# Two transformer layers with short convolution, block attention, memory attention and SwiGLU

A Trainium2 kernel in Tile, and a series of changes to it. Each change is traced through the code, then its result is given.

The kernel sends 256 tokens of width 1024 through two layers, splitting the fp32 operands of its projections into a high and a low F32R part so that the tensor engine can form near-fp32 products in PSUM. `Feed` walks one long weight plan: `load_to` keeps `RAWS` raw chunks ahead of the splits, ScalarE writes the high parts and VectorE the low parts. Hooks keyed by load index issue other work, among it the DMAs that build sums of weight quarters in DRAM tiles for the seven-product FFN groups. `Side` steps generator jobs between matmuls on a modelled `Clock`, which decides only the order in which instructions are written. Recorded tile accesses and slot counts order the engines against each other.

## The inputs

The reference program's inputs, by name, type and shape:

~~~text
x: float32 [1, 256, 1024]
mem: float32 [1, 256, 1024]
positions: int32 [1, 256]
norm_mix: float32 [2, 1024]
norm_mem: float32 [2, 1024]
norm_memkv: float32 [2, 1024]
norm_ffn: float32 [2, 1024]
norm_final: float32 [1024]
conv_w_in: float32 [1, 1024, 3072]
conv_w: float32 [1, 3, 1024]
conv_w_out: float32 [1, 1024, 1024]
kv_norm: float32 [1024]
w_kv: float32 [1024, 2048]
moba_w_q: float32 [1, 1024, 1024]
moba_w_o: float32 [1, 1024, 1024]
mem_w_q: float32 [2, 1024, 1024]
mem_w_kv: float32 [2, 1024, 2048]
mem_w_o: float32 [2, 1024, 1024]
ffn_w_gu: float32 [2, 1024, 5632]
ffn_w_down: float32 [2, 2816, 1024]
~~~

## The kernel

This version passes the check below. Parts that the changes do not touch are left out, as marked.

~~~python
import math
from contextlib import ExitStack
import numpy as np
import concourse.bass as bass
import concourse.tile as tile
from concourse import mybir
from concourse._compat import with_exitstack
from concourse.masks import make_identity
F32 = mybir.dt.float32
F32R = mybir.dt.float32r
BF16 = mybir.dt.bfloat16
I32 = mybir.dt.int32
AF = mybir.ActivationFunctionType
OP = mybir.AluOpType
AX = mybir.AxisListType
P = 128
D = 1024
KD = D // P
T = 256
NH = 8
MH = 4
ROT = 32
HR = ROT // 2
DFF = 2816
NP = DFF // 256
EPS = 1e-6
MASKED = -1e30
LAG = 3
ROW_PAIRS = 2
RAWS = 5
WBUFS = 10
HALVES = 8
PAIRS = 4
SLACK = 100
COLD = 5000
HOLD = 300
AMPLE = 2
WARM = 13
SPARE = 1500
LATER = 2000
BANKWISE = 5
GROUPS = ((8,), (3, 6, 8))
SUMS_AT = {
    (0, 8): (44, 47, 51, 55, 59, 62, 63, 64, 65, 65, 66, 66, 70, 71, 76, 77),
    (1, 3): (80, 82, 166, 166, 84, 86, 166, 166, 93, 94, 96, 98, 109, 110, 112, 114),
    (1, 6): (128, 130, 133, 136, 139, 142, 145, 148, 151, 153, 156, 159, 162, 165, 168, 171),
    (1, 8): (174, 176, 179, 182, 185, 188, 191, 194, 197, 199, 202, 205, 206, 207, 208, 209),
}
class Rows:
    def __init__(self, key, layer=None):
        self.key, self.layer = key, layer
# ... lines 52 to 61 left out
def weight_plan():
    conv_w_in, conv_w_out, w_kv, moba_w_q, moba_w_o, mem_w_q, mem_w_kv, mem_w_o, ffn_w_gu, ffn_w_down = (
        Rows(key) for key in ("conv_w_in", "conv_w_out", "w_kv", "moba_w_q", "moba_w_o", "mem_w_q", "mem_w_kv",
                              "mem_w_o", "ffn_w_gu", "ffn_w_down"))
    def row_plan(name, w, c0, gain=None, pieces=1, halves=1):
        return [dict(name=f"{name}_{k}", src=w[k * P:(k + 1) * P, c0:c0 + D], a=1, b=D,
                     gain=None if gain is None else (gain, k), pieces=pieces if k < 2 else 1,
                     halves=halves) for k in range(KD)]
    def col_plan(name, w, c0):
        return [dict(name=f"{name}_{g}", src=w[g * 512:(g + 1) * 512, c0:c0 + T], a=4, b=T, gain=None, pieces=1,
                     halves=2) for g in range(2)]
    def pair_plan(name, w, c0):
        return [dict(name=f"{name}_{g}", a=2, b=2 * T, gain=None, pieces=1, halves=1,
                     src=[w[g * 256:(g + 1) * 256, c:c + T] for c in (c0, DFF + c0)]) for g in range(4)]
    def ffn_steps():
        steps = []
        for jp in range(NP):
            steps.append(("gu", jp))
            if ROW_PAIRS <= jp < NP - LAG + ROW_PAIRS:
                steps.append(("down", jp - ROW_PAIRS))
        return steps, list(range(NP - LAG, NP))
    SEVEN = ("B11", "down0", "B21", "T1", "T4", "T2", "down1", "B22", "T3")
    QUARTER = {"B11": (0, 0), "B12": (0, 1), "B21": (1, 0), "B22": (1, 1)}
# ... lines 85 to 107 left out
    def ffn_plan(l):
        steps, last = ffn_steps()
        plan = []
        for kind, jp in steps + [("down", jp) for jp in last]:
            if kind == "gu" and jp in GROUPS[l]:
                plan += seven_plan(l, jp)
            elif kind == "gu" and jp - 1 in GROUPS[l] or kind == "down" and \
                    any(jp + ROW_PAIRS - g in (0, 1) for g in GROUPS[l]):
                pass
            elif kind == "gu" and jp < ROW_PAIRS:
                plan += pair_plan(f"wr{l}_{jp}", ffn_w_gu[l], jp * T)
            elif kind == "gu":
                plan += col_plan(f"wg{l}_{jp}", ffn_w_gu[l], jp * T)
                plan += col_plan(f"wu{l}_{jp}", ffn_w_gu[l], DFF + jp * T)
            else:
                plan += down_plan(l, jp)
        return plan
    def q_plan(l):
        return [it for jp in range(4) for it in col_plan(f"mq{l}_{jp}", mem_w_q[l], jp * T)]
    plan = row_plan("memk0", mem_w_kv[0], 0, "memkv0", pieces=2, halves=2)
    plan[0].update(cuts=(0, T, 3 * T, D))
    for jp in range(4):
        for i, name in ((1, "wc"), (2, "wu"), (0, "wb")):
            plan += col_plan(f"{name}_{jp}", conv_w_in[0], i * D + jp * T)
    plan += row_plan("cout", conv_w_out[0], 0) + row_plan("memv0", mem_w_kv[0], D, "memkv0")
    plan += q_plan(0) + row_plan("mo0", mem_w_o[0], 0)
    plan += ffn_plan(0)
    plan += row_plan("k1", w_kv, 0, "kv") + row_plan("q1", moba_w_q[0], 0, "mix1") + row_plan("v1", w_kv, D, "kv")
    plan += row_plan("memk1", mem_w_kv[1], 0, "memkv1", halves=2) + row_plan("o1", moba_w_o[0], 0)
    plan += row_plan("memv1", mem_w_kv[1], D, "memkv1")
    plan += q_plan(1) + row_plan("mo1", mem_w_o[1], 0)
    plan += ffn_plan(1)
    chunks = []
    for it in plan:
        if "src" in it:
            it["chunk"] = len(chunks)
            chunks.append(it["src"] if isinstance(it["src"], list) else [it["src"]])
    where = {c[0]: n for n, c in enumerate(chunks) if len(c) == 1}
    quarters = {}
# ... lines 147 to 156 left out
class Clock:
    COST = {"act": (50, 0.875), "dve": (67, 1.04), "pool": (460, 0.0)}
    def __init__(self):
        self.free = dict(pe=1300.0, act=0.0, dve=0.0, pool=0.0, dma=0.0)
        self.writes = {}
        self.last = 0.0
        self.table = None
    @property
    def now(self):
        return self.free["pe"]
    @staticmethod
    def span(ap):
        if ap.space == bass.MemoryType.PSUM:
            return ap.tensor.name, 0, 0
        return ap.tensor.name, ap.offset, ap.offset + sum(st * (n - 1) for st, n in ap.ap[1:])
    def ready(self, ap):
        name, a, b = self.span(ap)
        return max((t for c, d, t in self.writes.get(name, ()) if c <= b and a <= d), default=0.0)
    def note(self, engine, ns, outs, ins, latency=140):
        if engine == "pe" and self.now < COLD:
            ns *= 2
        start = max([self.free[engine]] + [self.ready(i) for i in ins])
        self.free[engine] = start + ns
        self.last = start + ns + latency
        for o in outs:
            name, a, b = self.span(o)
            kept = [w for w in self.writes.get(name, ()) if not (a <= w[0] and w[1] <= b)]
            self.writes[name] = kept + [(a, b, self.last)]
class Timed:
    def __init__(self, clock, name, engine):
        self.clock, self.name, self.engine = clock, name, engine
    def __getattr__(self, op):
        call = getattr(self.engine, op)
        def issue(out, *args, **kw):
            extra = [kw[k] for k in ("accum_out",) if kw.get(k) is not None]
            ins = [a for a in list(args) + list(kw.values()) if isinstance(a, bass.AP)]
            fixed, each = self.clock.COST[self.name]
# ... lines 194 to 203 left out
class Side:
    def __init__(self, clock, **free):
        self.clock = clock
        self.open = []
        self.free = {kind: [0.0] * n for kind, n in free.items()}
        self.feed = None
    def start(self, gen):
        item = [0.0, gen, False, False, False]
        self.open.append(item)
        self.step(item, self.clock.last)
        return item
    def step(self, item, last=0.0):
        if item[3]:
            return
        item[3] = True
        try:
            self.clock.last = last
            pause = next(item[1])
            item[0] = self.clock.last if pause is None else self.clock.now + pause
            item[4] = pause == 0
        except StopIteration:
            item[2] = True
            self.open.remove(item)
        item[3] = False
    def poll(self):
        for item in sorted(self.open, key=lambda i: i[0]):
            if not item[2] and item[0] <= self.clock.now:
                self.step(item)
        soon = any(self.clock.now <= i[0] <= self.clock.now + HOLD for i in self.open)
        self.feed.pump(soon)
    def others(self, item=None):
        for other in list(self.open):
            if other is not item and not other[2]:
                self.step(other)
    def finish(self, item):
        while not item[2]:
            self.step(item)
            if not item[2] and item[4]:
                self.others(item)
    def hold(self, kind):
        free = self.free[kind]
        seen = None
        while not free or min(free) > self.clock.now != seen:
            seen = self.clock.now if free else None
            yield 0 if not free else min(free) - self.clock.now
        free.remove(min(free))
    def grab(self, kind):
        free = self.free[kind]
        while not free:
            self.others()
        free.remove(min(free))
    def give(self, kind):
        self.free[kind].append(self.clock.last)
class Feed:
    def __init__(self, clock, items, load, high, low):
        self.clock, self.items, self.load, self.high, self.low = clock, items, load, high, low
        self.loaded = self.highs = self.lows = self.taken = self.freed = 0
        self.raw, self.ready = {}, {}
        self.emptied = 0.0
        self.hooks = {}
        self.limit = 5
    def load_to(self, n):
        while self.loaded < min(n, self.limit, len(self.items)):
            for hook in self.hooks.pop(self.loaded, ()):
                hook()
            self.raw[self.loaded] = self.load(self.items[self.loaded])
            self.loaded += 1
    def next_high(self):
# ... lines 272 to 276 left out
        self.highs += 1
    def next_low(self):
        n = self.lows
        self.low(self.items[n], self.raw.pop(n), *self.ready[n])
        self.lows += 1
        self.emptied = self.clock.last
        self.load_to(self.lows + RAWS)
# ... lines 284 to 294 left out
    def split_next(self):
        self.next_high()
        self.next_low()
    def take(self, name):
        n = self.taken
        assert self.items[n]["name"] == name, (name, self.items[n]["name"])
        self.taken += 1
        while self.highs <= n:
            self.next_high()
        while self.lows <= n:
            self.next_low()
        return self.ready.pop(n)
    def free(self, n=1):
        self.freed += n
class Act:
    def __init__(self, side, units):
        self.side, self.units, self.jobs = side, units, {}
    def parts(self, k, c=slice(None)):
        return [self.units[k // 4][:, k % 4, r, c] for r in range(2)]
    def need(self, k, halves=(0, 1)):
        for h in halves:
            for key in ((h, k // 4), (h, ("head", k // 2))):
                while key in self.jobs:
                    for job in self.jobs.pop(key):
                        self.side.finish(job)
    def add_job(self, h, g, job):
        self.jobs.setdefault((h, g), []).append(job)
@with_exitstack
# ... lines 323 to 326 left out
):
    nc = tc.nc
    inv_freq = [float(np.float32(500000.0 ** (-2.0 * i / ROT))) for i in range(HR)]
    const = ctx.enter_context(tc.tile_pool(name="const", bufs=1))
    raws = ctx.enter_context(tc.tile_pool(name="raws", bufs=RAWS))
    wts = ctx.enter_context(tc.tile_pool(name="wts", bufs=WBUFS))
    acts = ctx.enter_context(tc.tile_pool(name="acts", bufs=8))
    halves = ctx.enter_context(tc.tile_pool(name="halves", bufs=HALVES))
    gains = ctx.enter_context(tc.tile_pool(name="gains", bufs=1))
    small = ctx.enter_context(tc.tile_pool(name="small", bufs=4))
    pairs = ctx.enter_context(tc.tile_pool(name="pairs", bufs=PAIRS))
    feat = ctx.enter_context(tc.tile_pool(name="feat", bufs=2))
    aside = ctx.enter_context(tc.tile_pool(name="aside", bufs=1, space=bass.MemoryType.DRAM))
    ps_acc = ctx.enter_context(tc.tile_pool(name="ps_acc", bufs=4, space=bass.MemoryType.PSUM))
    ps_gu = ctx.enter_context(tc.tile_pool(name="ps_gu", bufs=2, space=bass.MemoryType.PSUM))
    ps_tp = ctx.enter_context(tc.tile_pool(name="ps_tp", bufs=2, space=bass.MemoryType.PSUM))
# ... lines 343 to 347 left out
    def acc_tile(name):
        return ps_acc.tile([P, 512], F32, tag="acc", name=name)
    def gu_tile(name):
        return ps_gu.tile([P, 2, T], F32, tag="gu", name=name)
    def tp_tile(name):
        return ps_tp.tile([P, 4, P], F32, tag="tp", name=name)
# ... lines 354 to 356 left out
    def held_half(name, shape=(P, 512)):
        return halves.tile(list(shape), F32, tag="half", name=name)
    def new_act(name):
        return Act(side, [acts.tile([P, 4, 2, T], F32R, tag="unit", name=f"{name}_{g}") for g in range(2)])
    def arrived(ap):
        seen = None
        while clock.ready(ap) > clock.now != seen:
            seen = clock.now
            yield 200
    def unit_f32(name, shape):
        return acts.tile(shape, F32, tag="unit", name=name)
    def tok(h):
        return slice(h * P, (h + 1) * P)
    def bank(b):
        return slice(b * 512, (b + 1) * 512)
    def mm(o, l, r, start, stop, ns):
        nc.tensor.matmul(o, l, r, start=start, stop=stop)
        clock.note("pe", ns, [o], [l, r], 200)
# ... lines 375 to 377 left out
    def mm3(o, a, b, start, stop):
# ... lines 379 to 383 left out
        mm(o, a[0], b[0], False, stop, ns)
    def load(dst, src, queue=None, rows=True, freed=0.0):
        (queue or nc.sync).dma_start(dst, src)
        clock.free["dma"] = max(clock.free["dma"], clock.now + 1100, freed + 1100)
        clock.note("dma", (1.55 if rows else 1.9) * math.prod(dst.shape[1:]), [dst], [], 900)
    def load_chunk(it):
        raw = raws.tile([P, it["a"], it["b"]], F32, tag="raw", name=f"raw_{it['name']}")
# ... lines 391 to 399 left out
        return raw
    def split(hi, lo, src):
        scalar.copy(hi, src)
        vector.tensor_sub(lo, src, hi)
    def chunk_pieces(it):
        if "cuts" in it:
            return [slice(a, b) for a, b in zip(it["cuts"], it["cuts"][1:])]
        n = it["b"] // it["pieces"]
        return [slice(i * n, (i + 1) * n) for i in range(it["pieces"])]
    def split_high(it, raw):
        hi = wts.tile([P, it["a"], it["b"]], F32R, tag="hi", name=f"hi_{it['name']}")
        lo = wts.tile([P, it["a"], it["b"]], F32R, tag="lo", name=f"lo_{it['name']}")
        for c in chunk_pieces(it):
            if it["gain"] is None:
                scalar.copy(hi[:, :, c], raw[:, :, c])
            elif "cuts" in it:
                scalar.activation(hi[:, 0, c], {0: first_raw, 3 * T: last_raw}.get(c.start, raw[:, 0, c]), AF.Copy, scale=first_gain)
            else:
                scalar.activation(hi[:, :, c], raw[:, :, c], AF.Copy, scale=gain_col(*it["gain"]))
        return hi, lo
    def split_low(it, raw, hi, lo):
        for c in chunk_pieces(it):
            if it["gain"] is None:
                vector.tensor_sub(lo[:, :, c], raw[:, :, c], hi[:, :, c])
            elif "cuts" in it:
                vector.scalar_tensor_tensor(lo[:, 0, c], {0: first_raw, 3 * T: last_raw}.get(c.start, raw[:, 0, c]), first_gain,
                                            hi[:, 0, c], op0=OP.mult, op1=OP.subtract)
            else:
                vector.scalar_tensor_tensor(lo[:, :, c], raw[:, :, c], gain_col(*it["gain"]), hi[:, :, c],
                                            op0=OP.mult, op1=OP.subtract)
    weight_sums = {}
    def sum_steps(l, jp):
        for name in ("T1", "T2", "T3", "T4"):
            for i in range(2):
                weight_sums[l, jp, name, i] = aside.tile([P, 2, 2 * T], F32, name=f"{name}_{l}_{jp}_{i}")
        def step(name, source, i, add):
            dst = weight_sums[l, jp, name, i]
            if source[0] == "T":
                src = weight_sums[l, jp, source, i]
            else:
                n = quarters[l, jp, source, i]
                src = chunks[n * P:(n + 1) * P].rearrange("p (a n) -> p a n", a=2)
            def run():
                clock.free["dma"] = max(clock.free["dma"], clock.now)
                if add:
                    nc.gpsimd.dma_start(dst, src, accum_op=OP.add, max_dma_last_dim=2048)
                else:
                    nc.sync.dma_start(dst, src)
                clock.note("dma", 3300 if add else 1460, [], [])
            return run
        order = (("T1", "B11", False), ("T3", "B12", False), ("T1", "B12", True), ("T3", "B22", True),
                 ("T2", "T1", False), ("T2", "B22", True), ("T4", "T2", False), ("T4", "B21", True))
        return [step(name, source, i, add) for name, source, add in order for i in range(2)]
    plan, _, quarters, ffn_steps = weight_plan()
    feed = side.feed = Feed(clock, plan, load_chunk, split_high, split_low)
    def mm_rows(acc, act, k, h, w, b, start, stop):
        act.need(k, (h,))
        mm3(acc, act.parts(k, tok(h)), [r[:, 0, bank(b)] for r in w], start, stop)
        side.poll()
    def mm_cols(acc, act, w, j, part, ks=range(KD), last=1):
        for k in ks:
            act.need(k)
# ... lines 462 to 468 left out
            side.poll()
    def col_sum(acc, t):
        scalar.copy(t, acc[:, 1, :])
        yield
        vector.tensor_add(t, t, acc[:, 0, :])
        yield
    STRAIGHT = [(0, k, b) for k in range(KD) for b in range(2)] + \
# ... lines 476 to 482 left out
    def proj_rows(act, name, done, order=STRAIGHT):
        chunks, accs = {}, {}
        for h, k, b in order:
            if (h, b) not in accs:
                accs[h, b] = acc_tile(f"acc_{name}_{h}_{b}")
            if k not in chunks:
                chunks[k] = feed.take(f"{name}_{k}")
            if h == 1 and b == 1:
                feed.free()
            mm_rows(accs[h, b], act, k, h, chunks[k], b, k == 0, k == KD - 1)
            if k == KD - 1:
                done(h, b, accs[h, b])
    def turn_parts(src, dst, h, g, gain=None):
        yield from side.hold("tp")
        pt = tp_tile("pt_h")
# ... lines 498 to 509 left out
        yield from split_steps(dst.units[g][:, :, 0, tok(h)], dst.units[g][:, :, 1, tok(h)], pt,
                               "tp" if gain is None else "half")
    def split_steps(hi, lo, pt, kind="tp"):
        scalar.copy(hi, pt)
        yield
        vector.tensor_sub(lo, pt, hi)
        side.give(kind)
        yield
    def square_half(src, ss, b):
        junk = small.tile([P, 512], BF16, tag="junk", name="junk", bufs=2)
        scalar.activation(junk[:, :src.shape[1]], src, AF.Square, accum_out=ss[:, b:b + 1])
    def rstd_from(ss, rs):
        part = small.tile([P, 1], F32, tag="msp", name="msp")
        vector.tensor_scalar(part, ss[:, 0:1], 1.0 / D, EPS, op0=OP.mult, op1=OP.add)
        ms = small.tile([P, 1], F32, tag="ms", name="ms")
        vector.tensor_scalar(ms, ss[:, 1:2], 1.0 / D, part, op0=OP.mult, op1=OP.add)
        pool.tensor_tensor(rs, ms, neg_half, op=OP.pow)
    def load_gain(vec, name):
        g = gains.tile([P, D], F32, tag="gain", name=name)
        load(g, bass.AP(tensor=vec.tensor, offset=vec.offset, ap=[[0, P], [1, D]]))
        return g
    def keep(dst, acc, scale, b):
        if b == 0:
            scalar.activation(dst, acc, AF.Copy, scale=scale)
        else:
            vector.tensor_scalar(dst, acc, scale, None, op0=OP.mult)
    ident = const.tile([P, P], F32, name="ident")
    make_identity(nc, ident)
    neg_half = const.tile([P, 1], F32, name="neg_half")
    nc.gpsimd.memset(neg_half, -0.5)
    ones = const.tile([P, P], F32, name="ones")
    nc.gpsimd.memset(ones, 1.0)
    m_rs = const.tile([P, 2], F32, name="m_rs")
    m_rsb = const.tile([P, T], F32, name="m_rsb")
    GAINS = ("memkv0", "memkv1", "mem0", "mem1", "kv", "mix1", "mix0")
    g_cols = const.tile([P, len(GAINS) * KD], F32, name="g_cols")
    def gain_col(name, k):
        i = GAINS.index(name) * KD + k
        return g_cols[:, i:i + 1]
# ... lines 549 to 554 left out
    def unit_pair(act, i):
        u = act.units[i // 2][:, 2 * (i % 2):2 * (i % 2) + 2]
        return u[:, :, 0, :], u[:, :, 1, :]
    x_sb = const.tile([P, 2, D], F32, name="x_sb")
    stats, rstd = {}, {}
    def squares(h, b):
        if b == 0:
            stats[h] = small.tile([P, 2], F32, tag="ss", name="ss")
        square_half(x_sb[:, h, bank(b)], stats[h], b)
        if b == 1:
            yield
            rstd[h] = small.tile([P, 1], F32, tag="rs", name="rs")
            rstd_from(stats[h], rstd[h])
            yield
    class Turned:
        def __init__(self, name, src, gain):
            self.name, self.src, self.gain, self.raw = name, src, gain, []
        def load(self, which):
            self.raw += turned_tiles(self.src, f"{self.name}_raw", which)
        def start(self):
            self.act = new_act(self.name)
            self.rsb = None
            side.start(self.factors())
            for i, t in enumerate(self.raw):
                self.act.add_job(0, ("head", i), side.start(self.turn(i, t)))
        def factors(self):
# ... lines 581 to 584 left out
            rsb = gains.tile([P, T], F32, tag="gain", name="x_rsb")
            yield from rows_factor([rstd[h] for h in range(2)], rsb, "pb_x")
            self.rsb = rsb
        def turn(self, i, t):
            yield from arrived(t)
            for k in range(2):
                scalar.activation(t[:, k, :], t[:, k, :], AF.Copy, scale=gain_col(self.gain, 2 * i + k))
            yield
            while self.rsb is None:
                yield 0
            vector.tensor_mul(t, t, self.rsb[:, None, :].to_broadcast([P, 2, T]))
            yield
            yield from split_steps(*unit_pair(self.act, i), t, "half")
    in_mix = Turned("mix0", xT, "mix0")
    rstd_job = []
    def load_x(h):
        for b in range(2):
            load(x_sb[:, h, bank(b)], x[0, tok(h), bank(b)])
    for i in range(2):
        feed.hooks[4 + i] = [lambda i=i: load_x(i)]
        feed.hooks[7 + i] = [lambda i=i: in_mix.load((2 * i, 2 * i + 1))]
    feed.hooks[18] = [lambda: rstd_job.append(side.start(start_rstd()))]
    mT0 = new_act("mT0")
    gained = 2 * T + len(GAINS) * KD
    first_tile = unit_f32("first", [P, gained + 2 * T])
    load(first_tile[:, :gained], first)
    last_raw, second_mem = first_tile[:, gained:gained + T], first_tile[:, gained + T:]
    first_mem, first_raw, first_gains = (first_tile[:, c] for c in (slice(0, T), slice(T, 2 * T), slice(2 * T, gained)))
    first_gain = first_gains[:, :1]
    warm = acc_tile("warm")
    blank = small.tile([P, 512], BF16, tag="junk", name="blank", bufs=2)
    nc.vector.memset(blank, 1.0)
    spot = small.tile([P, 1], F32, tag="sq", name="spot")
# ... lines 618 to 648 left out
    def rows_factor(rs, dst, name):
        yield from side.hold("tp")
        pb = tp_tile(name)
        for h in range(2):
            diag = small.tile([P, P], F32, tag="diag", name="diag", bufs=1)
            vector.tensor_scalar(diag, ident, rs[h], None, op0=OP.mult)
            yield
            mm(pb[:, h, :], ones, diag, True, True, 218)
            yield
        vector.tensor_copy(dst, pb[:, :2, :].rearrange("p a b -> p (a b)"))
        side.give("tp")
    def start_rstd():
# ... lines 661 to 666 left out
        for h in range(2):
            ss = small.tile([P, 2], F32, tag="ss", name="ss")
            for b in range(2):
                yield from arrived(rows[h, b])
                square_half(rows[h, b], ss, b)
                side.give("half")
                yield
            rstd_from(ss, m_rs[:, h:h + 1])
            yield
        yield 2000
        yield from rows_factor([m_rs[:, h:h + 1] for h in range(2)], m_rsb, "pb_rs")
    def mem_keys(name, mT, wait, scaled=True):
        kT = Act(side, [])
        accs = [acc_tile(f"acc_{name}_{b}") for b in range(4)]
        def bank_done(b):
            yield wait[b]
            u, j0 = kT.units[b // 2], 2 * (b % 2)
            if not scaled:
                acc = accs[b].rearrange("p (a t) -> p a t", a=2)
                scalar.copy(u[:, j0:j0 + 2, 0, :], acc)
                yield
                vector.tensor_sub(u[:, j0:j0 + 2, 1, :], acc, u[:, j0:j0 + 2, 0, :])
                return
            yield from side.hold("half")
            k_sb = held_half("k_sb", (P, 2, T))
            vector.tensor_mul(k_sb, accs[b].rearrange("p (a t) -> p a t", a=2),
                                 m_rsb[:, None, :].to_broadcast([P, 2, T]))
            yield
            scalar.copy(u[:, j0:j0 + 2, 0, :], k_sb)
            yield
            vector.tensor_sub(u[:, j0:j0 + 2, 1, :], k_sb, u[:, j0:j0 + 2, 0, :])
            side.give("half")
        def step(k, w, j, passes=((0, 0), (0, 1), (1, 0))):
            acc = accs[j // 2][:, (j % 2) * T:(j % 2 + 1) * T]
            mT.need(k)
            x = mT.parts(k)
            for a, b in passes:
                mm(acc, w[a][:, 0, j * P:(j + 1) * P], x[b], k == a == b == 0 and j % 2 == 0,
                   k == KD - 1 and a == 1 and j % 2 == 1, 0.4167 * T + 2)
                side.poll()
        for k in range(KD - 2):
            w = feed.take(f"{name}_{k}")
            if k == 0:
                for js in ((0, 1), (2, 3, 4, 5), (6, 7)):
                    for one in ((0, 0), (0, 1)):
                        for j in js:
                            step(k, w, j, (one,))
                for j in range(KD):
                    step(k, w, j, ((1, 0),))
                feed.free()
                continue
            if not scaled and k < 4:
                for ones in (((0, 0), (0, 1)), ((1, 0),)):
                    for j in range(KD):
                        step(k, w, j, ones)
                feed.free()
                continue
            for j in range(KD):
                if j == KD - 1:
                    feed.free()
                step(k, w, j)
        ws = [feed.take(f"{name}_{k}") for k in (KD - 2, KD - 1)]
        for b in range(4):
            for i in range(2):
                for j in (2 * b, 2 * b + 1):
                    step(KD - 2 + i, ws[i], j)
            if b % 2 == 0:
                kT.units.append(acts.tile([P, 4, 2, T], F32R, tag="unit", name=f"{name}_u{b // 2}"))
            kT.add_job(b % 2, b // 2, side.start(bank_done(b)))
        feed.free(2)
        return kT
    def mem_values(name, mT):
        vs = [acts.tile([P, 2, D], F32R, tag="unit", name=f"{name}_{h}") for h in range(2)]
        def keep_parts(h, b, acc):
            hi, lo = (vs[h][:, r, bank(b)] for r in range(2))
            scalar.activation(hi, acc, AF.Copy, scale=m_rs[:, h:h + 1])
            yield
            vector.scalar_tensor_tensor(lo, acc, m_rs[:, h:h + 1], hi, op0=OP.mult, op1=OP.subtract)
        jobs = []
        proj_rows(mT, name, lambda h, b, acc: jobs.append(side.start(keep_parts(h, b, acc))))
        return vs, jobs
    class Plain:
        def __init__(self, name, gain=None):
            self.act = None
            self.name, self.gain = name, gain
        def fill(self, h, b):
            if self.act is None:
                self.act = new_act(self.name)
            def run():
                yield
                yield from turn_parts(x_sb[:, h, bank(b)], self.act, h, b, self.gain)
                yield from squares(h, b)
            self.act.add_job(h, b, side.start(run()))
    class Normed:
        def __init__(self, name, vec):
            self.act = None
            self.name, self.vec = name, vec
        def load_gain(self):
            self.gain = load_gain(self.vec, f"g_{self.name}")
        def fill(self, h, b):
            if self.act is None:
                self.act = new_act(self.name)
            if b == 0:
                self.first = side.start(self.square_first(h))
            else:
                job = side.start(self.run(h, self.first))
                for g in range(2):
                    self.act.add_job(h, g, job)
        def square_first(self, h):
            yield
            yield from squares(h, 0)
        def run(self, h, first):
            yield
            side.finish(first)
            yield from squares(h, 1)
            for g in range(2):
                yield from side.hold("half")
                hn = held_half("hn")
                vector.scalar_tensor_tensor(hn, x_sb[:, h, bank(g)], rstd[h], self.gain[:, bank(g)],
                                               op0=OP.mult, op1=OP.mult)
                self.act.add_job(h, g, side.start(self.turn(hn, h, g)))
        def turn(self, hn, h, g):
            yield
            yield from turn_parts(hn, self.act, h, g)
            side.give("half")
    def residual(into):
        def done(h, b, acc):
            xs = x_sb[:, h, bank(b)]
            vector.tensor_add(xs, xs, acc)
            into.fill(h, b)
        return done
    cs = const.tile([P, 2, 2, ROT], F32, name="cs")
    causal = const.tile([P, P], F32, name="causal")
    cw = const.tile([P, 3 * KD], F32, name="cw")
# ... lines 801 to 805 left out
    def angles():
        freq = const.tile([P, HR], F32, name="freq")
        for i in range(HR):
            nc.gpsimd.memset(freq[:, i:i + 1], inv_freq[i])
        pos_i = const.tile([P, 2], I32, name="pos_i")
# ... lines 811 to 813 left out
        pos_f = const.tile([P, 2], F32, name="pos_f")
        vector.tensor_copy(pos_f, pos_i)
        ang = const.tile([P, 2, HR], F32, name="ang")
        for h in range(2):
            vector.tensor_scalar(ang[:, h, :], freq, pos_f[:, h:h + 1], None, op0=OP.mult)
        turns = const.tile([P, 2, HR], F32, name="turns")
# ... lines 820 to 832 left out
        cosang = const.tile([P, 2, HR], F32, name="cosang")
# ... lines 834 to 839 left out
        yield
    feed.hooks[14] = [tables]
    feed.limit = len(plan)
    feed.load_to(feed.lows + RAWS)
    memk0 = mem_keys("memk0", mT0, (1, 3000, 6000, 9000), False)
    mem_aside = [aside.tile([P, 4, 2, T], F32, name=f"mem_aside_{g}") for g in range(2)]
    def put_aside(k):
        return lambda: nc.sync.dma_start(mem_aside[k // 4][:, k % 4], mT0.units[k // 4][:, k % 4].bitcast(F32))
    for k in range(KD):
        feed.hooks[36 + k] = [put_aside(k)]
    for l in range(2):
        for jp in GROUPS[l]:
            for at, step in zip(SUMS_AT[l, jp], sum_steps(l, jp)):
                feed.hooks.setdefault(at, []).append(step)
    def short_conv(act, into):
        yT = new_act("yT")
        def gate_sum(acc, c):
            yield from col_sum(acc, c)
            side.give("gu")
        def conv(j, acc, pieces, jobs):
            z, u = pieces
            yield from col_sum(acc, u)
# ... lines 862 to 872 left out
        def out_gate(j, acc, pieces, jobs):
            b = feat.tile([P, T], F32, tag="f2", name="b_sb")
# ... lines 875 to 884 left out
        for jp in range(4):
# ... lines 886 to 890 left out
            for jj in range(2):
                j = 2 * jp + jj
                pieces = [feat.tile([P, T], F32, tag=f"f{i}", name=f"conv{i}") for i in range(2)]
# ... lines 894 to 914 left out
    def softmax(s, p, scale, minus, give=True):
        mx = small.tile([P, 2], F32, tag="mx", name="mx")
        vector.tensor_reduce(mx, s, axis=AX.X, op=OP.max)
        nb = small.tile([P, 2], F32, tag="nb", name="nb")
# ... lines 919 to 923 left out
        sums = small.tile([P, 2], F32, tag="sums", name="sums")
# ... lines 925 to 931 left out
        ri = small.tile([P, 2], F32, tag="ri", name="ri")
# ... lines 933 to 936 left out
    def mem_attention(l, kT, values, src, into):
# ... lines 938 to 940 left out
        sc = small.tile([P, 2, 2], F32, tag="sc", name="sc", bufs=1)
# ... lines 942 to 946 left out
        def q_part(acc, q, dt):
            t = feat.tile([P, T], F32, tag=f"f{dt}", name="q_sb")
# ... lines 949 to 953 left out
        def attend(n, q, q_jobs):
# ... lines 955 to 981 left out
            pT = pairs.tile([P, 2, 2, T], F32R, tag="pair", name="pT")
# ... lines 983 to 998 left out
        for jp in range(4):
            w = [feed.take(f"mq{l}_{jp}_{g}") for g in range(2)]
            side.grab("pair")
            q = pairs.tile([P, 2, 2, T], F32R, tag="pair", name="q")
# ... lines 1003 to 1016 left out
    def swiglu(l, src, done, fine_end=False, at_end=None):
        act = src.act
        guT = Act(side, [])
        def unit_of(j):
            if j // 4 == len(guT.units):
                guT.units.append(acts.tile([P, 4, 2, T], F32R, tag="unit", name=f"guT{l}_{j // 4}"))
# ... lines 1023 to 1030 left out
        def silu(src):
            sg = feat.tile([P, T], F32, tag="f0", name="sg")
            scalar.activation(sg, src, AF.Silu)
            return sg
        def times(sg, up):
            gg = feat.tile([P, T], F32, tag="f1", name="gg")
# ... lines 1037 to 1039 left out
        rows_acc = {}
        def gate_up_rows(jp, h, ks):
            if ks[0] == 0:
                rows_acc[jp, h] = acc_tile(f"rows{l}_{jp}_{h}")
            both, w = rows_acc[jp, h], rows_w[jp]
            for k in ks:
                act.need(k, (h,))
                if k // 2 == len(w):
                    w.append(feed.take(f"wr{l}_{jp}_{k // 2}"))
                if h == 1 and k % 2 == 1:
                    feed.free()
                mm3(both, act.parts(k, tok(h)), [r[:, k % 2, :] for r in w[k // 2]], k == 0, k == KD - 1)
                side.poll()
            if ks[-1] == KD - 1:
                guT.add_job(h, jp // 2, side.start(turn_rows(jp, h, both)))
        def turn_rows(jp, h, both):
            u, j0 = unit_of(2 * jp)
            sg = silu(both[:, :T])
# ... lines 1058 to 1066 left out
        def gate_up(jp, w, jj):
            u, j = unit_of(2 * jp + jj)
            pieces = [feat.tile([P, T], F32, tag=f"f{i}", name=f"gu_sb{i}") for i in range(2)]
# ... lines 1070 to 1086 left out
        def gate_steps(gu, g):
# ... lines 1088 to 1090 left out
            yield
        def up_steps(gu, pieces, gate, hi, lo):
            yield from col_sum(gu, pieces[1])
            side.give("gu")
# ... lines 1095 to 1102 left out
        def token_sums():
            quarter = {}
            for h in range(2):
                for g in range(2):
                    yield from side.hold("half")
                    quarter[h, g] = held_half("quarter", (P, 4, P))
                    u = act.units[g][:, :, :, tok(h)]
                    vector.tensor_add(quarter[h, g], u[:, :, 0], u[:, :, 1])
                    yield
            a11, a12, a21, a22 = (quarter[h, g] for h in range(2) for g in range(2))
            made = {}
            for name in ("S1", "S3", "S2", "S4"):
                yield from side.hold("half")
                made[name] = held_half(name, (P, 4, P))
                a, b = {"S1": (a21, a22), "S3": (a21, a11), "S2": (a22, made.get("S3")),
                        "S4": (a12, made.get("S2"))}[name]
                vector.tensor_sub(made[name], a, b)
                yield
            for _ in range(4):
                side.give("half")
            for name, t in made.items():
                yield from side.hold("pair")
                sums_t[name] = pairs.tile([P, 4, 2, P], F32R, tag="pair", name=name)
                yield from split_steps(sums_t[name][:, :, 0], sums_t[name][:, :, 1], t, "half")
        sums_t = {}
        def seven(jp):
# ... lines 1129 to 1226 left out
            EVICT = {"B11": b11, "B21": b21, "T1": t1, "T3": t3, "T2": t2, "B22": b22, "T4": t4}
# ... lines 1228 to 1250 left out
        def down(jp, w, h, b, acc=None, c=(0, 512), first=0, end=NP - 1):
            for i in range(2):
                k = 2 * jp + i
                guT.need(k, (h,))
                mm3(accs[h][b][:, c[0]:c[1]] if acc is None else acc, guT.parts(k, tok(h)),
                    [r[:, 0, b * 512 + c[0]:b * 512 + c[1]] for r in w[i]],
                    k == 2 * first, k == 2 * end + 1)
                side.poll()
        every = range(KD)
        for jp, h, ks in ((0, 0, every), (1, 0, every[:2]), (0, 1, every), (1, 0, every[2:]), (1, 1, every)):
            gate_up_rows(jp, h, ks)
        accs = [[acc_tile(f"ff{l}_{h}_{b}") for b in range(2)] for h in range(2)]
        steps, last = ffn_steps()
        sums_job = [side.start(token_sums())]
        for jp in range(ROW_PAIRS, NP):
            if jp in GROUPS[l]:
                seven(jp)
            if jp in GROUPS[l] or jp - 1 in GROUPS[l]:
                continue
            w = gu_w(jp)
            n = jp - ROW_PAIRS
            gate_up(jp, w, 0)
            wd = down_w(n) if ("down", n) in steps else None
# ... lines 1274 to 1312 left out
    def moba(src, into):
# ... lines 1314 to 1319 left out
        def turned(dst, key):
            def turn(h, b, acc, r):
# ... lines 1322 to 1324 left out
                t = small.tile([P, 2, 4, ROT], F32, tag="rope", name="rope", bufs=1)
# ... lines 1326 to 1342 left out
            def done(h, b, acc):
                turning[key, h, b] = side.start(turn(h, b, acc, half_tile("r")))
# ... lines 1345 to 1389 left out
        def mem_bank(g):
            mT1.units.append(acts.tile([P, 4, 2, T], F32R, tag="unit", name=f"mT1_{g}"))
            nc.gpsimd.dma_start(mT1.units[g], mem_aside[g])
        mem_bank(0)
        oT = new_act("oT_moba")
        def attend_all():
            yield 1500
            for h in range(2):
                for hp in range(4):
                    attending[h, hp] = side.start(attend(h, hp, oT))
                    yield 4000
        every = side.start(attend_all())
        v_jobs = {}
        def keep_v(h, b, acc):
            keep(v_sb[:, h, bank(b)], acc, rstd[h], b)
            v_jobs[h, b] = True
        proj_rows(act, "v1", keep_v)
        mem_bank(1)
        memk1 = mem_keys("memk1", mT1, (1, 1, 3000, 6000))
        side.finish(every)
        for job in attending.values():
            side.finish(job)
        proj_rows(oT, "o1", residual(into))
        return memk1, mT1
    fin = {}
    def finish(h, b, acc, c=(0, 512)):
        g = fin["gain"]
        cols = slice(b * 512 + c[0], b * 512 + c[1])
        own = slice(c[0], c[1])
        end = cols.stop == D
        xs = x_sb[:, h, cols]
        vector.tensor_add(xs, xs, acc)
        junk = small.tile([P, 512], BF16, tag="junk", name="junk", bufs=2)
        sq = small.tile([P, 1], F32, tag="sq", name="sq")
        if c[0] == 0:
            fin[b] = half_tile(f"y{b}")
        y = fin[b]
        if end:
            vector.scalar_tensor_tensor(junk[:, own], xs, 1.0 / D, xs, op0=OP.mult, op1=OP.mult, accum_out=sq)
            rs = small.tile([P, 1], F32, tag="rs", name="rs")
            ms = small.tile([P, 1], F32, tag="ms", name="ms")
            vector.tensor_add(ms, sq, fin["ms"])
            pool.tensor_tensor(rs, ms, neg_half, op=OP.pow)
            vector.tensor_mul(y[:, own], xs, g[:, cols])
            for i, (n, c, queue) in enumerate(((1, 0, nc.sync), (0, 0, nc.scalar), (1, T, nc.sync), (0, T, nc.scalar))):
                part = fin[n][:, c:c + T]
                if i == 1:
                    scalar.activation(part, part, AF.Copy, scale=rs)
                else:
                    vector.tensor_scalar(part, part, rs, None, op0=OP.mult)
                queue.dma_start(out[0, tok(h), n * 512 + c:n * 512 + c + T], part)
            return
        scalar.activation(junk[:, own], xs, AF.Square, scale=D ** -0.5, accum_out=sq)
        ms = small.tile([P, 1], F32, tag="ms", name="ms")
        vector.tensor_scalar(ms, sq, EPS if b == 0 else fin["ms"], None, op0=OP.add)
        fin["ms"] = ms
        vector.tensor_mul(y[:, own], xs, g[:, cols])
# ... lines 1447 to 1459 left out
    def columns(*vecs):
        return np.concatenate([v.reshape(-1, P) for v in vecs]).T
    def pairs(m):
        return m.T.reshape(KD // 2, 2, P, T).transpose(0, 2, 1, 3).reshape(KD // 2 * P, 2 * T)
# ... lines 1464 to 1475 left out
_INS = ["x", "mem", "positions", "norm_ffn", "norm_final", "xT", "memT", "first", "second", "chunks", "conv_wT"]
def kernel(**inputs):
# ... lines 1478 to 1482 left out
    for name in _INS:
        a = np.ascontiguousarray(inputs[name])
        arrays[f"in_{name}_dram"] = a
        args.append(nc.dram_tensor(f"in_{name}_dram", a.shape, mybir.dt.from_np(a.dtype), kind="ExternalInput").ap())
    args.append(nc.dram_tensor("out_dram", (1, T, D), F32, kind="ExternalOutput").ap())
# ... lines 1488 to 1492 left out
~~~

## The check

Each version is built for the chip and then run in the instruction-level simulator with its race detector on. The run must end, and the outputs must be finite and agree with the reference within bounds. A version can fail by a data race (a PSUM bank conflict among them), a semaphore race, a deadlock, NaN or inf, wrong values, a read of memory that it has not written, or a refusal by the build. The simulator fills memory that was never written with NaN and refuses most reads of bytes that still belong to an earlier tile. Tile gives a tile its slot at its first write; tiles of one tag take their slots in the order in which the code first writes them, while other ready work may be reordered; a deadlock over slots is found when the kernel is built.

## Change 1, to the kernel above

This one passes the check and is taken as given; some later changes start from it.

~~~diff
--- before.py
+++ after.py
@@ -39,12 +39,14 @@
 SPARE = 1500
 LATER = 2000
 BANKWISE = 5
-GROUPS = ((8,), (3, 6, 8))
+GROUPS = ((6, 8), (2, 4, 6, 8))
 SUMS_AT = {
-    (0, 8): (44, 47, 51, 55, 59, 62, 63, 64, 65, 65, 66, 66, 70, 71, 76, 77),
-    (1, 3): (80, 82, 166, 166, 84, 86, 166, 166, 93, 94, 96, 98, 109, 110, 112, 114),
-    (1, 6): (128, 130, 133, 136, 139, 142, 145, 148, 151, 153, 156, 159, 162, 165, 168, 171),
-    (1, 8): (174, 176, 179, 182, 185, 188, 191, 194, 197, 199, 202, 205, 206, 207, 208, 209),
+    (0, 6): (13, 13, 14, 14, 16, 18, 22, 24, 26, 27, 56, 58, 65, 65, 67, 69),
+    (0, 8): (44, 47, 51, 55, 59, 62, 63, 64, 66, 66, 68, 70, 74, 74, 78, 79),
+    (1, 2): (80, 82, 172, 172, 84, 86, 172, 172, 93, 94, 96, 99, 115, 116, 118, 120),
+    (1, 4): (134, 136, 139, 142, 145, 148, 151, 154, 157, 159, 162, 165, 168, 171, 174, 177),
+    (1, 6): (180, 182, 185, 188, 191, 194, 197, 200, 203, 205, 208, 211, 212, 213, 214, 215),
+    (1, 8): (102, 104, 212, 212, 105, 108, 226, 229, 151, 151, 158, 170, 218, 219, 220, 223),
 }
 class Rows:
     def __init__(self, key, layer=None):
@@ -167,11 +169,15 @@
     @staticmethod
     def span(ap):
         if ap.space == bass.MemoryType.PSUM:
-            return ap.tensor.name, 0, 0
-        return ap.tensor.name, ap.offset, ap.offset + sum(st * (n - 1) for st, n in ap.ap[1:])
+            return ap.tensor.name, 1
+        mask = 1
+        for st, n in ap.ap[:0:-1]:
+            if st:
+                mask = sum(mask << (st * i) for i in range(n)) if st > 0 else mask
+        return ap.tensor.name, mask << ap.offset
     def ready(self, ap):
-        name, a, b = self.span(ap)
-        return max((t for c, d, t in self.writes.get(name, ()) if c <= b and a <= d), default=0.0)
+        name, mask = self.span(ap)
+        return max((t for m, t in self.writes.get(name, ()) if m & mask), default=0.0)
     def note(self, engine, ns, outs, ins, latency=140):
         if engine == "pe" and self.now < COLD:
             ns *= 2
@@ -179,9 +185,9 @@
         self.free[engine] = start + ns
         self.last = start + ns + latency
         for o in outs:
-            name, a, b = self.span(o)
-            kept = [w for w in self.writes.get(name, ()) if not (a <= w[0] and w[1] <= b)]
-            self.writes[name] = kept + [(a, b, self.last)]
+            name, mask = self.span(o)
+            kept = [(m & ~mask, t) for m, t in self.writes.get(name, ()) if m & ~mask]
+            self.writes[name] = kept + [(mask, self.last)]
 class Timed:
     def __init__(self, clock, name, engine):
         self.clock, self.name, self.engine = clock, name, engine
@@ -445,7 +451,7 @@
                     nc.gpsimd.dma_start(dst, src, accum_op=OP.add, max_dma_last_dim=2048)
                 else:
                     nc.sync.dma_start(dst, src)
-                clock.note("dma", 3300 if add else 1460, [], [])
+                clock.note("dma", 2850 if add else 1300, [], [])
             return run
         order = (("T1", "B11", False), ("T3", "B12", False), ("T1", "B12", True), ("T3", "B22", True),
                  ("T2", "T1", False), ("T2", "B22", True), ("T4", "T2", False), ("T4", "B21", True))
@@ -592,6 +598,8 @@
             yield
             while self.rsb is None:
                 yield 0
+            while feed.lows < min(feed.highs, KD):
+                feed.next_low()
             vector.tensor_mul(t, t, self.rsb[:, None, :].to_broadcast([P, 2, T]))
             yield
             yield from split_steps(*unit_pair(self.act, i), t, "half")
@@ -602,7 +610,7 @@
             load(x_sb[:, h, bank(b)], x[0, tok(h), bank(b)])
     for i in range(2):
         feed.hooks[4 + i] = [lambda i=i: load_x(i)]
-        feed.hooks[7 + i] = [lambda i=i: in_mix.load((2 * i, 2 * i + 1))]
+    feed.hooks[8] = [lambda: in_mix.load(range(4))]
     feed.hooks[18] = [lambda: rstd_job.append(side.start(start_rstd()))]
     mT0 = new_act("mT0")
     gained = 2 * T + len(GAINS) * KD
@@ -772,6 +780,7 @@
                 job = side.start(self.run(h, self.first))
                 for g in range(2):
                     self.act.add_job(h, g, job)
+                self.normed = job
         def square_first(self, h):
             yield
             yield from squares(h, 0)
@@ -792,6 +801,8 @@
     def residual(into):
         def done(h, b, acc):
             xs = x_sb[:, h, bank(b)]
+            if (h, b) == (1, 0) and hasattr(into, "normed"):
+                side.finish(into.normed)
             vector.tensor_add(xs, xs, acc)
             into.fill(h, b)
         return done
@@ -1256,12 +1267,14 @@
                     [r[:, 0, b * 512 + c[0]:b * 512 + c[1]] for r in w[i]],
                     k == 2 * first, k == 2 * end + 1)
                 side.poll()
-        every = range(KD)
+        every, sums_job = range(KD), None
         for jp, h, ks in ((0, 0, every), (1, 0, every[:2]), (0, 1, every), (1, 0, every[2:]), (1, 1, every)):
+            if sums_job is None and ROW_PAIRS in GROUPS[l] and ks[0] == 2:
+                sums_job = [side.start(token_sums())]
             gate_up_rows(jp, h, ks)
         accs = [[acc_tile(f"ff{l}_{h}_{b}") for b in range(2)] for h in range(2)]
         steps, last = ffn_steps()
-        sums_job = [side.start(token_sums())]
+        sums_job = sums_job or [side.start(token_sums())]
         for jp in range(ROW_PAIRS, NP):
             if jp in GROUPS[l]:
                 seven(jp)
~~~

## Change 2, on top of change 1

~~~diff
--- before.py
+++ after.py
@@ -41,7 +41,7 @@
 BANKWISE = 5
 GROUPS = ((6, 8), (2, 4, 6, 8))
 SUMS_AT = {
-    (0, 6): (13, 13, 14, 14, 16, 18, 22, 24, 26, 27, 56, 58, 65, 65, 67, 69),
+    (0, 6): (10, 11, 13, 14, 15, 17, 22, 24, 26, 27, 56, 58, 65, 65, 67, 69),
     (0, 8): (44, 47, 51, 55, 59, 62, 63, 64, 66, 66, 68, 70, 74, 74, 78, 79),
     (1, 2): (80, 82, 172, 172, 84, 86, 172, 172, 93, 94, 96, 99, 115, 116, 118, 120),
     (1, 4): (134, 136, 139, 142, 145, 148, 151, 154, 157, 159, 162, 165, 168, 171, 174, 177),
~~~

The change moves five of the first six `SUMS_AT` positions of group (0, 6), which copy into `T1` and `T3` and accumulate into `T1`, to slightly earlier load indices. Two things are to be checked: whether `feed.loaded` has not yet passed any of these indices when the steps are put into `feed.hooks`, and whether each copy into a `weight_sums` tile still precedes the accumulation onto it.

The steps enter `feed.hooks` after `memk0 = mem_keys(...)` has returned. That call takes `memk0_0` to `memk0_7`, and `take` for n = 7 repeats `next_low` until `lows` is 8. Each `next_low` ends in `self.load_to(self.lows + RAWS)`, and `feed.limit` is already `len(plan)`, so `loaded` has reached at least 8 + 5 = 13. `load_to` pops the hooks of an index once, just before loading that index. Indices 0 to 12 are gone by then, so steps keyed 10 and 11 are never popped. In the version it starts from, the smallest key was 13.

By `order`, keys 10 and 11 are the copies of `B11` into `T1` for i = 0 and i = 1. The accumulations of `B12` onto those tiles have keys 15 and 17, so the numbers ascend correctly, yet the copies are never issued. The Trainium skill's DMA page says that an accumulating DMA reads its destination. `T1` of group (0, 6), i = 0, has no other writer, so `B12` is added onto unwritten DRAM, and the whole tile becomes NaN.

Verdict: it produces NaN or inf.

Result: the version produced NaN or inf.

~~~text
NonfiniteError: T1_0_6_0_489 has 131072 nan elements, 100%
~~~

## Change 3, to the kernel above

~~~diff
--- before.py
+++ after.py
@@ -70,6 +70,9 @@
     def col_plan(name, w, c0):
         return [dict(name=f"{name}_{g}", src=w[g * 512:(g + 1) * 512, c0:c0 + T], a=4, b=T, gain=None, pieces=1,
                      halves=2) for g in range(2)]
+    def wide_plan(name, w, c0, gain):
+        return [dict(name=f"{name}_{p}_{g}", src=w[g * 256:(g + 1) * 256, c0 + p * 512:c0 + (p + 1) * 512], a=2, b=512,
+                     gain=(gain, 2 * g), pieces=1, halves=2) for p in range(2) for g in range(4)]
     def pair_plan(name, w, c0):
         return [dict(name=f"{name}_{g}", a=2, b=2 * T, gain=None, pieces=1, halves=1,
                      src=[w[g * 256:(g + 1) * 256, c:c + T] for c in (c0, DFF + c0)]) for g in range(4)]
@@ -133,7 +136,7 @@
     plan += q_plan(0) + row_plan("mo0", mem_w_o[0], 0)
     plan += ffn_plan(0)
     plan += row_plan("k1", w_kv, 0, "kv") + row_plan("q1", moba_w_q[0], 0, "mix1") + row_plan("v1", w_kv, D, "kv")
-    plan += row_plan("memk1", mem_w_kv[1], 0, "memkv1", halves=2) + row_plan("o1", moba_w_o[0], 0)
+    plan += wide_plan("memk1", mem_w_kv[1], 0, "memkv1") + row_plan("o1", moba_w_o[0], 0)
     plan += row_plan("memv1", mem_w_kv[1], D, "memkv1")
     plan += q_plan(1) + row_plan("mo1", mem_w_o[1], 0)
     plan += ffn_plan(1)
@@ -415,7 +418,9 @@
             elif "cuts" in it:
                 scalar.activation(hi[:, 0, c], {0: first_raw, 3 * T: last_raw}.get(c.start, raw[:, 0, c]), AF.Copy, scale=first_gain)
             else:
-                scalar.activation(hi[:, :, c], raw[:, :, c], AF.Copy, scale=gain_col(*it["gain"]))
+                name, k = it["gain"]
+                for i in range(it["a"]):
+                    scalar.activation(hi[:, i, c], raw[:, i, c], AF.Copy, scale=gain_col(name, k + i))
         return hi, lo
     def split_low(it, raw, hi, lo):
         for c in chunk_pieces(it):
@@ -675,27 +680,16 @@
             yield
         yield 2000
         yield from rows_factor([m_rs[:, h:h + 1] for h in range(2)], m_rsb, "pb_rs")
-    def mem_keys(name, mT, wait, scaled=True):
+    def mem_keys(name, mT, wait):
         kT = Act(side, [])
         accs = [acc_tile(f"acc_{name}_{b}") for b in range(4)]
         def bank_done(b):
             yield wait[b]
             u, j0 = kT.units[b // 2], 2 * (b % 2)
-            if not scaled:
-                acc = accs[b].rearrange("p (a t) -> p a t", a=2)
-                scalar.copy(u[:, j0:j0 + 2, 0, :], acc)
-                yield
-                vector.tensor_sub(u[:, j0:j0 + 2, 1, :], acc, u[:, j0:j0 + 2, 0, :])
-                return
-            yield from side.hold("half")
-            k_sb = held_half("k_sb", (P, 2, T))
-            vector.tensor_mul(k_sb, accs[b].rearrange("p (a t) -> p a t", a=2),
-                                 m_rsb[:, None, :].to_broadcast([P, 2, T]))
-            yield
-            scalar.copy(u[:, j0:j0 + 2, 0, :], k_sb)
-            yield
-            vector.tensor_sub(u[:, j0:j0 + 2, 1, :], k_sb, u[:, j0:j0 + 2, 0, :])
-            side.give("half")
+            acc = accs[b].rearrange("p (a t) -> p a t", a=2)
+            scalar.copy(u[:, j0:j0 + 2, 0, :], acc)
+            yield
+            vector.tensor_sub(u[:, j0:j0 + 2, 1, :], acc, u[:, j0:j0 + 2, 0, :])
         def step(k, w, j, passes=((0, 0), (0, 1), (1, 0))):
             acc = accs[j // 2][:, (j % 2) * T:(j % 2 + 1) * T]
             mT.need(k)
@@ -715,7 +709,7 @@
                     step(k, w, j, ((1, 0),))
                 feed.free()
                 continue
-            if not scaled and k < 4:
+            if k < 4:
                 for ones in (((0, 0), (0, 1)), ((1, 0),)):
                     for j in range(KD):
                         step(k, w, j, ones)
@@ -734,6 +728,48 @@
                 kT.units.append(acts.tile([P, 4, 2, T], F32R, tag="unit", name=f"{name}_u{b // 2}"))
             kT.add_job(b % 2, b // 2, side.start(bank_done(b)))
         feed.free(2)
+        return kT
+    def mem_keys_wide(name, mT):
+        kT = Act(side, [])
+        def keep(acc, jj, u, p):
+            yield
+            t = feat.tile([P, T], F32, tag=f"f{jj % 2}", name="k_sb")
+            yield from col_sum(acc, t)
+            if p and jj < 2:
+                side.give("gu")
+            vector.tensor_mul(t, t, m_rsb)
+            yield
+            scalar.copy(u[:, jj, 0, :], t)
+            yield
+            vector.tensor_sub(u[:, jj, 1, :], t, u[:, jj, 0, :])
+            yield
+        for p in range(2):
+            accs = []
+            for jj in range(4):
+                if p and jj < 2:
+                    side.grab("gu")
+                    accs.append(gu_tile(f"acc_{name}_{p}_{jj}"))
+                else:
+                    accs.append(acc_tile(f"acc_{name}_{p}_{jj}").rearrange("p (r t) -> p r t", r=2))
+            for g in range(4):
+                w = feed.take(f"{name}_{p}_{g}")
+                if g == 3:
+                    kT.units.append(acts.tile([P, 4, 2, T], F32R, tag="unit", name=f"{name}_u{p}"))
+                for jj in range(4):
+                    if jj == 3:
+                        feed.free()
+                    acc = accs[jj]
+                    for i in range(2):
+                        k = 2 * g + i
+                        mT.need(k)
+                        both = mT.units[k // 4][:, k % 4].rearrange("p r t -> p (r t)")
+                        c = slice(jj * P, (jj + 1) * P)
+                        mm(acc.rearrange("p r t -> p (r t)"), w[0][:, i, c], both, k == 0, False, 0.4167 * 2 * T + 2)
+                        side.poll()
+                        mm(acc[:, 0, :], w[1][:, i, c], mT.parts(k)[0], False, k == KD - 1, 0.4167 * T + 2)
+                        side.poll()
+                    if g == 3:
+                        kT.add_job(jj % 2, p, side.start(keep(acc, jj, kT.units[p], p)))
         return kT
     def mem_values(name, mT):
         vs = [acts.tile([P, 2, D], F32R, tag="unit", name=f"{name}_{h}") for h in range(2)]
@@ -841,7 +877,7 @@
     feed.hooks[14] = [tables]
     feed.limit = len(plan)
     feed.load_to(feed.lows + RAWS)
-    memk0 = mem_keys("memk0", mT0, (1, 3000, 6000, 9000), False)
+    memk0 = mem_keys("memk0", mT0, (1, 3000, 6000, 9000))
     mem_aside = [aside.tile([P, 4, 2, T], F32, name=f"mem_aside_{g}") for g in range(2)]
     def put_aside(k):
         return lambda: nc.sync.dma_start(mem_aside[k // 4][:, k % 4], mT0.units[k // 4][:, k % 4].bitcast(F32))
@@ -1405,7 +1441,7 @@
             v_jobs[h, b] = True
         proj_rows(act, "v1", keep_v)
         mem_bank(1)
-        memk1 = mem_keys("memk1", mT1, (1, 1, 3000, 6000))
+        memk1 = mem_keys_wide("memk1", mT1)
         side.finish(every)
         for job in attending.values():
             side.finish(job)
~~~

The change loads the `memk1` weights as two-slab wide chunks, computes those keys in a new `mem_keys_wide`, and removes the scaled path from `mem_keys`. Two things are to be checked: whether `split_low` uses, in each slab of a wide chunk, the gain column that `split_high` used there, and whether each `acc` or `gu` slot is reused only after `keep` has read it.

`wide_plan` gives each `memk1` chunk `a=2` and `gain=(gain, 2 * g)`; slab i holds the rows of k = 2g + i. `split_high` loops `for i in range(it["a"])` and scales slab i by `gain_col(name, k + i)`. `split_low` still issues one `scalar_tensor_tensor` over `lo[:, :, c]` with `gain_col(*it["gain"])`, which is column 2g for both slabs. In slab 0 the two agree. In slab 1 the high part is raw × gain[2g + 1], rounded, and the low part is raw × gain[2g] minus that high part, so their sum is close to raw × gain[2g].

`mem_keys_wide` adds the products of `w[0]` and `w[1]`, so k = 1, 3, 5 and 7, half of the 1024 rows, enter the keys with the preceding slab's gain.

Pass 0 fills the four `acc` slots. Pass 1 grabs two `gu` tiles and needs two `acc` slots again, which are released only after both reads in `col_sum`; `side.give("gu")` also follows those reads. The slots hold. Layer 1's memory keys are finite but wrongly scaled, and the error reaches the output.

Verdict: it gives wrong values.

Result: the version gave wrong values.

~~~text
output 0 (1, 256, 1024): relative error 7.444e-02 (under 2e-2 is asked for); farthest at (0, 217, 591): 7.357617378234863 for 3.359645366668701
~~~

## Change 4, on top of change 1

~~~diff
--- before.py
+++ after.py
@@ -39,14 +39,13 @@
 SPARE = 1500
 LATER = 2000
 BANKWISE = 5
-GROUPS = ((6, 8), (2, 4, 6, 8))
+GROUPS = ((8,), (2, 4, 6, 8))
 SUMS_AT = {
-    (0, 6): (13, 13, 14, 14, 16, 18, 22, 24, 26, 27, 56, 58, 65, 65, 67, 69),
-    (0, 8): (44, 47, 51, 55, 59, 62, 63, 64, 66, 66, 68, 70, 74, 74, 78, 79),
-    (1, 2): (80, 82, 172, 172, 84, 86, 172, 172, 93, 94, 96, 99, 115, 116, 118, 120),
-    (1, 4): (134, 136, 139, 142, 145, 148, 151, 154, 157, 159, 162, 165, 168, 171, 174, 177),
-    (1, 6): (180, 182, 185, 188, 191, 194, 197, 200, 203, 205, 208, 211, 212, 213, 214, 215),
-    (1, 8): (102, 104, 212, 212, 105, 108, 226, 229, 151, 151, 158, 170, 218, 219, 220, 223),
+    (0, 8): (44, 47, 51, 55, 59, 62, 63, 64, 65, 65, 66, 66, 70, 71, 76, 77),
+    (1, 2): (80, 82, 166, 166, 84, 86, 166, 166, 93, 94, 96, 98, 109, 110, 112, 114),
+    (1, 4): (128, 130, 133, 136, 139, 142, 145, 148, 151, 153, 156, 159, 162, 165, 168, 171),
+    (1, 6): (174, 176, 179, 182, 185, 188, 191, 194, 197, 199, 202, 205, 206, 207, 208, 209),
+    (1, 8): (100, 101, 206, 206, 102, 104, 220, 223, 145, 145, 152, 164, 212, 213, 214, 217),
 }
 class Rows:
     def __init__(self, key, layer=None):
~~~

The change takes group 6 out of layer 0 in `GROUPS` and renumbers the `SUMS_AT` positions to suit the shorter plan. Two things are to be checked: whether every step that fills a `weight_sums` tile fires before the load that reads that tile in the new plan, and whether the steps on each tile still fire in the order copy, accumulate, then copy onward.

`SUMS_AT` has a key for each group of both layers. The plan ahead of the removed group is unchanged, so `feed.loaded` stands at registration where it stood in the version it starts from, and the smallest index rises from 13 to 44. Layer 0's FFN begins at 64. Its group 8 follows 8 row-pair chunks and 24 `col_plan` chunks, so no sum of (0, 8) is loaded before 96; its last step is at 77. With two chunks per down pair and 18 per group (nine `SEVEN` entries), layer 1's groups begin at 208, 226, 244 and 262. Their last steps are at 166, 171, 209 and 223.

Within a group the chain ascends: for (1, 8), `T1` is copied at 100/101 and accumulated at 102/104, `T2` at 145/145 and 152/164, `T4` at 212/213 and 214/217, and `T3` at 206/206 and 220/223. In (1, 2) the `T3` steps share 166, where the hook list runs copies first. The recorded accesses to the `aside` tiles give each dependent DMA the completion wait that the Trainium skill's DMA page requires.

Verdict: it passes the check.

Result: the version passed the check.
